# A change to a kernel

A Trainium2 kernel in raw Bass. Each change is traced through the code before it is run; then its result is given, and at the end why.

## The inputs

From the reference program:

~~~python
D_MODEL = 1024
BATCH = 1
SEQ = 256
DEPTH = 1
N_BRANCH = 4
BRANCH_W = D_MODEL // 2
DN_HEADS = 4
DN_DK = BRANCH_W // DN_HEADS
DN_DV = BRANCH_W // DN_HEADS
DN_CHUNK = 64
CONV_W = 4
GM_GROUPS = 4
GM_CH = BRANCH_W // GM_GROUPS
GM_CHUNK = 128
SW_HEADS = 8
SW_KV_HEADS = 2
SW_HD = BRANCH_W // SW_HEADS
SW_WINDOW = 128
SW_BLOCK = 128
MEM_LEN = 256
XM_HEADS = 4
XM_HD = BRANCH_W // XM_HEADS
EPS = 1e-6
NEG_INF = -1e30
IN_SPLITS = [
    3 * BRANCH_W,
    BRANCH_W,
    DN_HEADS,
    DN_HEADS,
    2 * BRANCH_W,
    BRANCH_W,
    SW_HEADS * SW_HD,
    SW_KV_HEADS * SW_HD,
    SW_KV_HEADS * SW_HD,
    BRANCH_W,
    XM_HEADS * XM_HD,
    BRANCH_W,
    N_BRANCH * D_MODEL,
]
D_IN = sum(IN_SPLITS)
DEPTH_2 = 2
N_MIXERS = 2
RMS_EPS = 1e-6
FFN_HIDDEN = 2816
Q_BLOCK = 128
NEG = -1e30
MLA_HEADS = 16
MLA_Q_LORA = 384
MLA_KV_LORA = 256
MLA_NOPE = 64
MLA_ROPE = 32
MLA_V = 64
ROPE_THETA = 10000.0
NSA_HEADS = 16
NSA_GROUPS = 4
NSA_QK = 64
NSA_V = 64
def setup_inputs(seed=0):
    out = dict(first_inputs(seed))
    for name, value in second_inputs(seed + 1).items():
        if name != "x":
            out[name + "_2"] = value
    return out
def setup_inputs(seed=0):
    import zlib
    import numpy as np
    out = dict(_drawn_inputs(seed))
    spreads = {}
    factors = {'norm_mem': 5.956,
     'sinks': 6.086,
     'ffn_norm_a_2': 8.0,
     'mix_norm_2': 8.0,
     'ffn_norm_b_2': 8.0,
     'final_norm_2': 32.648,
     'mla_q_norm_2': 8.0,
     'mla_kv_norm_2': 8.0,
     'nsa_cmp_pos_k_2': 22.44,
     'nsa_cmp_pos_v_2': 30.912,
     'rel_bias_2': 4.884}
    for name, (base, spread) in spreads.items():
        noise = np.random.default_rng([zlib.crc32(name.encode()), seed]).standard_normal(out[name].shape)
        drawn = base * np.exp(spread * noise) if base else spread * noise
        out[name] = __import__('jax').numpy.asarray(drawn.astype(out[name].dtype))
    for name, factor in factors.items():
        out[name] = (out[name] * factor).astype(out[name].dtype)
    return out
~~~

## The kernel

This version passes the check below. Parts that the changes do not touch are left out, as marked.

~~~python
import numpy as np
from contextlib import ExitStack
import concourse.bass as bass
from concourse import mybir
F32 = mybir.dt.float32
F32R = mybir.dt.float32r
ALU = mybir.AluOpType
ACT = mybir.ActivationFunctionType
AX = mybir.AxisListType
P = 128
S = 256
TT = S // P
D = 1024
KC = D // P
TW = 2048
CW = TW // KC
SLOTS = 3
EPS = 1e-6
NEG = -1e30
FFN = 2816
FT = FFN // CW
BW = 512
NBR = 4
DN_H = 4
SW_H, SW_KV, SW_D, SW_WIN = 8, 2, 64, 128
XM_H = 4
MLA_H, MLA_QL, MLA_KVL, MLA_N, MLA_R, MLA_V = 16, 384, 256, 64, 32, 64
NSA_H, NSA_G, NSA_D = 16, 4, 64
NSA_R = NSA_H // NSA_G
CMP_L, CMP_ST = 32, 16
NCMP = (S - CMP_L) // CMP_ST + 1
BUCKETS = 32
PAIRS = TT * DN_H
# ... lines 34 to 40 left out
        for half in range(2):
# ... lines 42 to 51 left out
def ffn_names(f):
    t = [f"f{f}g0", f"f{f}u0"]
    for i in range(1, FT):
        t += [f"f{f}g{i}", f"f{f}u{i}", f"f{f}d{i - 1}"]
    return t + [f"f{f}d{FT - 1}"]
PLAN = plan()
USED = {"ba": KC * P, "ng": KC * P, "uq0": 1536, "uq1": 1536, "uq2": 1536, "uq3": 1536}
TILE = {n: i for i, n in enumerate(PLAN)}
NT = len(PLAN)
PLAIN = [n for n in PLAN if n[0] not in "fu" and n[:4] != "gate" and n != "pad"]
UNIT = {n: i for i, n in enumerate(PLAIN)}
VEC = {}
# ... lines 64 to 68 left out
NVEC = _at
ROW = {}
# ... lines 71 to 74 left out
NROW = _at
LEVELS = 7
CON = {}
# ... lines 78 to 82 left out
NCON = _at
def constants():
# ... lines 85 to 87 left out
    def put(name, a):
        con[:, CON[name]:CON[name] + a.shape[1]] = a
# ... lines 90 to 97 left out
    half = MLA_R // 2
# ... lines 99 to 101 left out
    rope[64:96] = np.tile(np.cos(ang), (2, 1))
# ... lines 103 to 118 left out
def lay_out(a):
    def cols(w, c0, n=CW):
        k = w.shape[0] // P
        return w[:, c0:c0 + n].reshape(k, P, n).transpose(1, 0, 2).reshape(P, k * n)
    def narrow(w, c0, n):
        return cols(np.concatenate([w[:, c0:c0 + n], np.zeros((D, P - n), np.float32)], axis=1), 0, P)
# ... lines 125 to 138 left out
    def put(name, t):
        stream[TILE[name], :, :t.shape[1]] = t
# ... lines 141 to 170 left out
    last = np.concatenate([win_m[:, 512:640], np.zeros((D, 64), np.float32), rope, rope[:, 16:],
                           rope[:, :16]], axis=1)
# ... lines 173 to 192 left out
    for name, v in (("onorm", a["dn_norm"][0]), ("gmn", a["gm_norm"][0]), ("bs", a["spatial_b"][0].reshape(-1)),
                    ("dtb", np.tile(a["dt_bias"][0], TT)), ("alog", np.tile(a["a_log"][0], TT)),
# ... lines 195 to 213 left out
def build(nc, A, out):
    ctx = ExitStack()
    with ctx:
        def sb(name, shape, dt=F32):
            return ctx.enter_context(nc.sbuf_tensor(name, shape, dt))
        def sem(name):
            return ctx.enter_context(nc.semaphore(name))
        raw = [sb(f"raw{i}", [P, TW]) for i in range(SLOTS)]
        high = [sb(f"high{i}", [P, TW], F32R) for i in range(SLOTS)]
        low = [sb(f"low{i}", [P, TW], F32R) for i in range(SLOTS)]
        x = sb("x", [P, TT, D])
        xs = sb("xs", [P, TT, D])
        nth = sb("nth", [P, KC, S], F32R)
        ntl = sb("ntl", [P, KC, S], F32R)
        vec = sb("vec", [P, NVEC])
        row = sb("row", [P, NROW])
        con = sb("con", [P, NCON])
        small = sb("small", [P, 1000])
        SCR = 14336
        scr = sb("scr", [P, SCR])
        with nc.sbuf_tensor("yth", [P, NBR, 4, S], F32R) as yth, \
                nc.sbuf_tensor("ytl", [P, NBR, 4, S], F32R) as ytl:
            pass
        hth = sb("hth", [P, 2, S], F32R)
        htl = sb("htl", [P, 2, S], F32R)
        late = sb("late", [P, 7168])
        ps = [ctx.enter_context(nc.psum_tensor(f"ps{i}", [P, 512], F32)) for i in range(8)]
        line = nc.dram_tensor("bias_by_distance", (NSA_H, 2 * S), F32).ap()
        def carve(memory, sizes, base=0):
            got, at = {}, base
            for name, size in sizes:
                got[name] = memory[:, at:at + size]
                at += size
            assert at <= memory.shape[1], (at, sizes)
            return got
        def c_(name, w):
            return con[:, CON[name]:CON[name] + w]
        ident, upto, before, ones = (c_(n, P) for n in ("ident", "upto", "before", "ones"))
        causal, window = c_("causal", 256), c_("window", 256)
        used_small = [0]
        def tiny(w):
            used_small[0] += w
            assert used_small[0] <= 1000
            return small[:, used_small[0] - w:used_small[0]]
        def r3(ap, a):
            return ap.rearrange("p (a b) -> p a b", a=a)
        def vcol(name, c):
            return vec[:, VEC[name] + c:VEC[name] + c + 1]
        def rowof(name, w):
            return row[:, ROW[name]:ROW[name] + w]
        at_buf = carve(scr, [("s", 1024), ("p", 1024)])
        at_s = [at_buf["s"][:, 0:512], at_buf["s"][:, 512:1024], xs[:, 0, 0:512]]
        at_p = [at_buf["p"][:, 512 * i:512 * i + 512] for i in range(2)]
        xm = carve(scr, [("k", 1024), ("v", 1024), ("q", 1024), ("z", 1024), ("y", 1024)], 2048)
        sw = carve(scr, [("q", 1024), ("k", 1024), ("v", 256), ("z", 1024), ("y", 1024)], 7168)
        gm = carve(scr, [("u", 1024), ("z", 1024), ("v", 1024), ("w", 512), ("wt", 512), ("sq", 1024)], 2048)
        dn = carve(scr, [("cin", 3108), ("cact", 3072), ("tok", 3072), ("kb", 1024), ("rw", 512),
                         ("kt", 1024), ("qt", 1024), ("qgt", 512), ("kd", 512)])
        mg = carve(scr, [("sg", 2048), ("prod", 2048), ("m", 2048), ("o", 2048), ("post", 1024)])
        ff = carve(scr, [("sg", 512), ("h", 512)])
        ml = carve(scr, [("buf", 2048), ("q", 4096), ("k", 4096), ("v", 2048), ("y", 2048)])
        mlc = carve(late, [("c", 1280), ("rot", 512), ("kr", 512)])
        ns = carve(scr, [("buf", 2048), ("q", 2048), ("ks", 2048), ("vs", 512), ("vw", 512), ("xk", 1024),
                         ("xv", 1024), ("bias", 4096)])
        ns_xk_at = 2048 + 2048 + 2048 + 512 + 512
        ns["kw"] = scr[:, ns_xk_at:ns_xk_at + 2048]
        nl = carve(late, [("w1", 4096), ("y", 2048), ("vc", 1024)])
        nt_ = carve(late, [("hot", 512), ("tbl", 16), ("line", 512)], 4096)
        sems = {}
        def s_(name):
            if name not in sems:
                sems[name] = ctx.enter_context(nc.semaphore(name))
            return sems[name]
        raw_here = [s_(f"raw_here{i}") for i in range(SLOTS)]
        w_high, w_low, w_used = s_("w_high"), s_("w_low"), s_("w_used")
        bank_done = [s_("bank_done0"), s_("bank_done1")]
        def val(base, i):
            return base if i is None else i[0] * i[1] + base
        def by(i, step):
            return None if i is None else (i, step)
        def split_high(act, t, i=None):
            act.wait_ge(raw_here[t % SLOTS], val(16 * (t // SLOTS + 1), by(i, 16)))
            if t >= SLOTS:
                act.wait_ge(w_used, val(t - SLOTS + 1, by(i, SLOTS)))
            n = TW if i is not None else USED.get(PLAN[t], TW)
            nc.scalar.activation(high[t % SLOTS][:, 0:n], raw[t % SLOTS][:, 0:n], ACT.Copy).then_inc(w_high, 1)
        def split_low(dve, t, i=None):
            dve.wait_ge(w_high, val(t + 1, by(i, SLOTS)))
            n = TW if i is not None else USED.get(PLAN[t], TW)
            nc.vector.tensor_tensor(low[t % SLOTS][:, 0:n], raw[t % SLOTS][:, 0:n],
                                    high[t % SLOTS][:, 0:n].bitcast(F32), ALU.subtract).then_inc(w_low, 1)
        def plain_free(name):
            return UNIT[name] // 2
        def bank_of(name):
            return 4 + UNIT[name] % 2
        class Chain:
            def __init__(self, eng, name):
                self.eng, self.sem, self.n = eng, s_(name), 0
            def mark(self, ins):
                ins.then_inc(self.sem, 1)
                self.n += 1
            def link(self, ins):
                self.mark(ins)
                self.eng.wait_ge(self.sem, self.n)
            def join(self):
                self.eng.wait_ge(self.sem, self.n)
        as3 = lambda ap, n: ap.rearrange("p (t c) -> p t c", t=n)
        TURNS = {
# ... lines 322 to 337 left out
        def turn_banks(name):
            n = TURNS[name][1]
            return [(b, turn_at[name] + b + 1, range(2 * b, min(2 * b + 2, n))) for b in range((n + 1) // 2)]
        def pe_turn(pe, name, waits={}):
            src = TURNS[name][0]
            for b, count, chunks in turn_banks(name):
                if b in waits:
                    pe.wait_ge(*waits[b])
                for c in chunks:
                    for t in range(TT):
                        at = 256 * (c - 2 * b) + P * t
                        last = nc.tensor.transpose(ps[b][:, at:at + P], src[:, t, P * c:P * c + P], ident)
                last.then_inc(turned, 1)
# ... lines 351 to 378 left out
        def turn_done(name):
            return turn_at[name] + len(turn_banks(name))
        x_ready = s_("x_ready")
        UPDATES = ["post", "ffn0", "mla", "ffn1", "ffn2", "nsa", "ffn3"]
        NORM_OF = {"f0": "post", "mx0": "ffn0", "f1": "mla", "f2": "ffn1", "mx1": "ffn2", "f3": "nsa",
                   "final": "ffn3"}
        def updated(name, t=TT - 1):
            return TT * UPDATES.index(name) + t + 1
        NORMS = ["mem", "pre", "post", "f0", "mx0", "f1", "f2", "mx1", "f3", "final"]
# ... lines 388 to 394 left out
        norm_sum, norm_mean, norm_root, norm_scaled = (s_(n) for n in ("norm_sum", "norm_mean", "norm_root",
                                                                      "norm_scaled"))
        def act_norm(act, name):
            src = norm_src.get(name, x)
            for t in range(TT):
                if name == "mem":
                    act.wait_ge(mem_here[t], 16)
                if name == "pre":
                    act.wait_ge(x_here, 16)
                if name in NORM_OF:
                    act.wait_ge(x_ready, updated(NORM_OF[name], t))
                nc.scalar.activation(xs[:, t, :], src[:, t, :], ACT.Square,
                                     accum_out=norm_ss[name][:, t:t + 1]).then_inc(norm_sum, 1)
        def pool_norm(pool, name):
            n = NORMS.index(name)
            for t in range(TT):
                pool.wait_ge(norm_sum, TT * n + t + 1)
                nc.gpsimd.tensor_scalar(norm_ms[name][:, t:t + 1], norm_ss[name][:, t:t + 1], 1.0 / D, EPS, ALU.mult,
                                        ALU.add).then_inc(norm_mean, 1)
                pool.wait_ge(norm_mean, TT * n + t + 1)
                nc.gpsimd.tensor_tensor(norm_rs[name][:, t:t + 1], norm_ms[name][:, t:t + 1], power[:, 0:1],
                                        ALU.pow).then_inc(norm_root, 1)
        def dve_norm(dve, name, gain=None, tiles=range(TT)):
            n = NORMS.index(name)
            src = norm_src.get(name, x)
            for t in tiles:
                dve.wait_ge(norm_root, TT * n + t + 1)
                root = norm_rs[name][:, t:t + 1]
                if gain is None:
                    ins = nc.vector.tensor_scalar(xs[:, t, :], src[:, t, :], root, None, ALU.mult)
                else:
                    ins = nc.vector.scalar_tensor_tensor(out=xs[:, t, :], in0=src[:, t, :], scalar=root, in1=gain,
                                                         op0=ALU.mult, op1=ALU.mult)
                ins.then_inc(norm_scaled, 1)
        def pe_norm(pe, name):
            n = NORMS.index(name)
            for t in range(TT):
                pe.wait_ge(norm_scaled, TT * n + t + 1)
                for b, _, chunks in turn_banks(name):
                    for c in chunks:
                        at = 256 * (c - 2 * b) + P * t
                        last = nc.tensor.transpose(ps[b][:, at:at + P], xs[:, t, P * c:P * c + P], ident)
                    if t == TT - 1:
                        last.then_inc(turned, 1)
        def split_product(out_, stat, mov, first, last):
            nc.tensor.matmul(out_, stat[0], mov[0], start=first, stop=False, skip_group_check=True)
            nc.tensor.matmul(out_, stat[0], mov[1], start=False, stop=False, skip_group_check=True)
            return nc.tensor.matmul(out_, stat[1], mov[0], start=False, stop=last, skip_group_check=True)
        def slot(t, k, w):
            return [h[t % SLOTS][:, 0:k * w].rearrange("p (k w) -> p k w", k=k) for h in (high, low)]
        def weights_here(pe, t, i=None):
            pe.wait_ge(w_low, val(t + 1, by(i, SLOTS)))
        def turned_chunk(pe, name, k):
            if isinstance(name, dict):
                if k in name:
                    pe.wait_ge(*name[k])
            elif name is not None and k % 2 == 0:
                pe.wait_ge(turn_low, turn_at[name] + k // 2 + 1)
        def by_feature(out_, wt, col, act_, ks, k0=0, pe=None, after=None):
            for k in range(ks):
                turned_chunk(pe, after, k)
                last = split_product(out_, [w[:, k, col:col + P] for w in wt],
                                     [a[:, k0 + k, :] for a in act_], k == 0, k == ks - 1)
            return last
        def by_token(out_, wt, col, n, act_, ks, t, k0=0, pe=None, after=None):
            for k in range(ks):
                turned_chunk(pe, after, k)
                last = split_product(out_, [a[:, k0 + k, P * t:P * t + P] for a in act_],
                                     [w[:, k, col:col + n] for w in wt], k == 0, k == ks - 1)
            return last
        NT_ = (nth, ntl)
        def pe_plain(pe, name, kind, after=None):
            t, out_ = TILE[name], ps[bank_of(name)]
            weights_here(pe, t)
# ... lines 469 to 487 left out
            else:
                last = by_feature(out_[:, 0:S], slot(t, KC, P), 0, NT_, KC)
            last.then_inc(w_used, 1)
        def read_bank(eng, name):
            eng.wait_ge(w_used, TILE[name] + 1)
            return ps[bank_of(name)]
        def bank_read(name, ins):
            ins.then_inc(bank_done[UNIT[name] % 2], 1)
        def wait_bank(eng, name):
            eng.wait_ge(bank_done[UNIT[name] % 2], UNIT[name] // 2 + 1)
        def padded(k, g, odd):
            return k[:, S * (2 * g + odd):S * (2 * g + odd) + S]
        UNITS = []
# ... lines 501 to 525 left out
        RING = 6
        at_mx, at_nm, at_sum, at_inv, at_sinkexp = ([tiny(TT) for _ in range(RING)] for _ in range(5))
        neg_sink = tiny(SW_H)
        def cols_of(u, t):
            return slice(0, 256) if t == 1 else slice(256, 384 if u["causal"] else 512)
        def pe_units(pe, first, n):
            def scores(a):
                u = UNITS[a]
                if a >= 2:
                    pe.wait_ge(at_max if u["causal"] and UNITS[a - 2]["causal"] else at_exp, a - 1)
                for t in (1, 0):
                    c = cols_of(u, t)
                    last = nc.tensor.matmul(ps[a % 2][:, c], u["q"][:, P * t:P * t + P],
                                            u["k"][:, 0:c.stop - c.start], start=True, stop=True)
                last.then_inc(at_scored, 1)
            def turn_probs(a):
                u = UNITS[a]
                pe.wait_ge(at_exp, a + 1)
                if a >= 2:
                    pe.wait_ge(at_copied[a % 2], a // 2)
                for c in range(0, cols_of(u, 0).stop, P):
                    last = nc.tensor.transpose(ps[2 + a % 2][:, c:c + P], at_s[a % 3][:, c:c + P], ident)
                last.then_inc(at_turned, 1)
# ... lines 549 to 569 left out
        def copy_probs(eng, a):
            w = cols_of(UNITS[a], 0).stop
            eng.wait_ge(at_turned, a + 1)
            if a >= 2:
                eng.wait_ge(at_out, a - 1)
            if a % 2 == 0:
                ins = nc.scalar.activation(at_p[0][:, 0:w], ps[2][:, 0:w], ACT.Copy)
            else:
                ins = nc.scalar.activation(at_p[1][:, 0:w], ps[3][:, 0:w], ACT.Copy)
            ins.then_inc(at_copied[a % 2], 1)
        def act_units(act, first, n, sinks=False):
            for a in range(first, first + n + 2):
                if a - 2 >= first:
                    copy_probs(act, a - 2)
                if a < first + n:
# ... lines 585 to 598 left out
                    last.then_inc(at_exp, 1)
        def dve_units(dve, ch, first, n, evac, sinks=False):
            for a in range(first, first + n + 4):
                if a < first + n:
# ... lines 603 to 631 left out
        def bc(ap, n):
            return ap.unsqueeze(2).broadcast_to([ap.shape[0], ap.shape[1], n])
        def rep(ap, n):
            return ap.unsqueeze(1).broadcast_to([ap.shape[0], n, ap.shape[1]])
# ... lines 636 to 639 left out
        def act_step(act, name):
            if TILE[name] + 2 < NT:
                split_high(act, TILE[name] + 2)
        def dve_step(dve, name):
            if TILE[name] + 2 < NT:
                split_low(dve, TILE[name] + 2)
# ... lines 646 to 682 left out
        DN_TURNS = [
# ... lines 684 to 690 left out
            def evac(a, o, inv):
                h = a - first
                for t in range(TT):
                    c = slice(d * h, d * h + d)
                    if z is None:
                        last = nc.vector.tensor_scalar(y[:, t, c], o[:, d * t:d * t + d], inv[:, t:t + 1], None,
                                                       ALU.mult)
                    else:
                        last = nc.vector.scalar_tensor_tensor(out=y[:, t, c], in0=o[:, d * t:d * t + d],
                                                              scalar=inv[:, t:t + 1], in1=z[:, t, c],
                                                              op0=ALU.mult, op1=ALU.mult)
                return last
            return evac
        ff_gate, ff_h, ff_hhigh, ff_hlow, ff_tile0 = (s_("ff_" + n) for n in ("gate", "h", "hhigh", "hlow",
                                                                           "tile0"))
        def pe_ffn(pe, f):
            tb = TILE[f"f{f}g0"]
            n0 = FT * f
            def gate(t, c, i=None, after=None):
                weights_here(pe, t, i)
                if c > 0:
                    pe.wait_ge(ff_gate, val(c, by(i, 1)))
                for j in range(2):
                    last = by_feature(ps[4][:, S * j:S * j + S], slot(t, KC, CW), P * j, NT_, KC, 0, pe,
                                      None if j else after)
                last.then_inc(w_used, 1)
            def up(t, c, i=None):
                weights_here(pe, t, i)
                if c > 0:
                    pe.wait_ge(ff_h, val(c, by(i, 1)))
                for j in range(2):
                    last = by_feature(ps[5][:, S * j:S * j + S], slot(t, KC, CW), P * j, NT_, KC)
                last.then_inc(w_used, 1)
            def down(t, c, i=None, first=False, last_=False):
                weights_here(pe, t, i)
                pe.wait_ge(ff_hlow, val(c + 1, by(i, 1)))
                w = slot(t, 2, D)
                for tt in range(TT):
                    for half in range(2):
                        for j in range(2):
                            last = split_product(ps[2 * tt + half][:, :],
                                                 [h[:, j, P * tt:P * tt + P] for h in (hth, htl)],
                                                 [a[:, j, 512 * half:512 * half + 512] for a in w],
                                                 first and j == 0, last_ and j == 1)
                    if last_ and tt == 0:
                        last.then_inc(ff_tile0, 1)
                last.then_inc(w_used, 1)
            gate(tb, n0, after=f"f{f}")
            up(tb + 1, n0)
            gate(tb + 2, n0 + 1)
            up(tb + 3, n0 + 1)
            down(tb + 4, n0, first=True)
            with pe.Fori(0, FT - 2) as i:
                gate(tb + 5, n0 + 2, i)
                up(tb + 6, n0 + 2, i)
                down(tb + 7, n0 + 1, i)
            down(tb + 3 * FT - 1, n0 + FT - 1, last_=True)
        def act_ffn(act, f):
            tb = TILE[f"f{f}g0"]
            n0 = FT * f
            def gated(t, c, i=None):
                act.wait_ge(w_used, val(t + 1, by(i, SLOTS)))
                if c > 0:
                    act.wait_ge(ff_h, val(c, by(i, 1)))
                nc.scalar.activation(ff["sg"], ps[4][:, :], ACT.Silu).then_inc(ff_gate, 1)
            def rounded(t_down_before, c, i=None):
                act.wait_ge(ff_h, val(c + 1, by(i, 1)))
                if t_down_before is not None:
                    act.wait_ge(w_used, val(t_down_before + 1, by(i, SLOTS)))
                nc.scalar.activation(hth[:, :, :], r3(ff["h"], 2), ACT.Copy).then_inc(ff_hhigh, 1)
            split_high(act, tb + 2)
            gated(tb, n0)
            split_high(act, tb + 3)
            split_high(act, tb + 4)
            rounded(None, n0)
            gated(tb + 2, n0 + 1)
            split_high(act, tb + 5)
            split_high(act, tb + 6)
            rounded(tb + 4, n0 + 1)
            with act.Fori(0, FT - 2) as i:
                split_high(act, tb + 7, i)
                gated(tb + 5, n0 + 2, i)
                split_high(act, tb + 8, i)
                split_high(act, tb + 9, i)
                rounded(tb + 7, n0 + 2, i)
            if tb + 3 * FT + 1 < NT:
                split_high(act, tb + 3 * FT + 1)
        def dve_ffn(dve, f):
            tb = TILE[f"f{f}g0"]
            n0 = FT * f
            def hidden(t, c, i=None):
                dve.wait_ge(w_used, val(t + 1, by(i, SLOTS)))
                dve.wait_ge(ff_gate, val(c + 1, by(i, 1)))
                if c > 0:
                    dve.wait_ge(ff_hlow, val(c, by(i, 1)))
                nc.vector.tensor_tensor(ff["h"], ff["sg"], ps[5][:, :], ALU.mult).then_inc(ff_h, 1)
            def rest(c, i=None):
                dve.wait_ge(ff_hhigh, val(c + 1, by(i, 1)))
                nc.vector.tensor_tensor(htl[:, :, :], r3(ff["h"], 2), hth[:, :, :].bitcast(F32), ALU.subtract)\
                    .then_inc(ff_hlow, 1)
            split_low(dve, tb + 2)
            split_low(dve, tb + 3)
            hidden(tb + 1, n0)
            split_low(dve, tb + 4)
            rest(n0)
            split_low(dve, tb + 5)
            hidden(tb + 3, n0 + 1)
            split_low(dve, tb + 6)
            rest(n0 + 1)
            with dve.Fori(0, FT - 2) as i:
                split_low(dve, tb + 7, i)
                split_low(dve, tb + 8, i)
                hidden(tb + 6, n0 + 2, i)
                split_low(dve, tb + 9, i)
                rest(n0 + 2, i)
            if tb + 3 * FT + 1 < NT:
                split_low(dve, tb + 3 * FT + 1)
            for tt in range(TT):
                if tt == 0:
                    dve.wait_ge(ff_tile0, f + 1)
                else:
                    dve.wait_ge(w_used, tb + 3 * FT)
                for half in range(2):
                    xo = x[:, tt, 512 * half:512 * half + 512]
                    last = nc.vector.scalar_tensor_tensor(out=xo, in0=ps[2 * tt + half][:, :], scalar=0.5,
                                                          in1=xo, op0=ALU.mult, op1=ALU.add)
                last.then_inc(x_ready, 1)
        mg_sig, mg_mul, mg_add, mg_high, mg_low, mg_post = (
            s_("mg_" + n) for n in ("sig", "mul", "add", "high", "low", "post"))
        MB = TILE["gate000"]
        MERGED = [(0, 4, 1), (4, 6, 2), (6, 8, 3)]
        def pe_merge_gates(pe, n, half, i=None):
            for g in range(2):
                t = MB + 6 * n + 3 * half + g
                pe.wait_ge(w_low, val(t + 1, by(i, 6)))
                q = 4 * n + 2 * half + g
                if q >= 2:
                    pe.wait_ge(mg_sig, val(q - 1, by(i, 4)))
                for j in range(2):
                    last = by_feature(ps[4 + g][:, S * j:S * j + S], slot(t, KC, CW), P * j, NT_, KC)
                last.then_inc(w_used, 1)
        def pe_merge_up(pe, n, half, i=None):
            t = MB + 6 * n + 3 * half + 2
            pe.wait_ge(w_low, val(t + 1, by(i, 6)))
            u = 2 * (2 * n + half)
            if u >= 2:
                pe.wait_ge(mg_mul, val(u, by(i, 4)))
            ys = (yth[:, n, :, :], ytl[:, n, :, :]) if i is None else \
                tuple(y[:, bass.ds(i + n, 1), :, :].rearrange("p o k s -> p (o k) s") for y in (yth, ytl))
            for c in range(4):
                last = by_feature(ps[c // 2][:, S * (c % 2):S * (c % 2) + S], slot(t, 4, 512), P * c, ys, 4)
            last.then_inc(w_used, 1)
        def act_merge_branch(act, n, i=None):
            for half in range(2):
                for g in range(2):
                    t = MB + 6 * n + 3 * half + g
                    if i is not None or half + g:
                        merge_split_high(act, t + 2, i)
                    act.wait_ge(w_used, val(t + 1, by(i, 6)))
                    if n > 0:
                        act.wait_ge(mg_mul, val(4 * (n - 1) + 2 * half + g + 1, by(i, 4)))
                    nc.scalar.activation(mg["sg"][:, 1024 * half + 512 * g:1024 * half + 512 * g + 512],
                                         ps[4 + g][:, :], ACT.Sigmoid).then_inc(mg_sig, 1)
                merge_split_high(act, MB + 6 * n + 3 * half + 4, i)
        def merge_split_high(act, t, i):
            act.wait_ge(raw_here[t % SLOTS], val(16 * (t // SLOTS + 1), by(i, 32)))
            act.wait_ge(w_used, val(t - SLOTS + 1, by(i, 6)))
            nc.scalar.activation(high[t % SLOTS][:], raw[t % SLOTS][:], ACT.Copy).then_inc(w_high, 1)
        def merge_split_low(dve, t, i):
            dve.wait_ge(w_high, val(t + 1, by(i, 6)))
            nc.vector.tensor_tensor(low[t % SLOTS][:], raw[t % SLOTS][:], high[t % SLOTS][:].bitcast(F32),
                                    ALU.subtract).then_inc(w_low, 1)
        def dve_merge_branch(dve, n, i=None):
            for half in range(2):
# ... lines 865 to 868 left out
                merge_split_low(dve, t + 4, i)
                dve.wait_ge(w_used, val(t + 3, by(i, 6)))
                for b in range(2):
                    q = 4 * n + 2 * half + b
                    c = slice(1024 * half + 512 * b, 1024 * half + 512 * b + 512)
                    dve.wait_ge(mg_sig, val(q + 1, by(i, 4)))
                    if n > 0:
                        dve.wait_ge(mg_add, val(4 * (n - 1) + 2 * half + b + 1, by(i, 4)))
                    nc.vector.tensor_tensor(mg["prod"][:, c], ps[b][:, :], mg["sg"][:, c], ALU.mult)\
                        .then_inc(mg_mul, 1)
                    dve.wait_ge(mg_mul, val(q + 1, by(i, 4)))
                    if n == 0 and i is None:
                        ins = nc.vector.tensor_copy(mg["m"][:, c], mg["prod"][:, c])
# ... lines 882 to 884 left out
        (ml_ss, ml_ms, ml_rs, ml_cs, ml_q, ml_qa, ml_qd, ml_ka, ml_kd, ml_va, ml_vd, ml_krd, ml_zero) = (
            s_("ml_" + n) for n in ("ss", "ms", "rs", "cs", "q", "qa", "qd", "ka", "kd", "va",
                                    "vd", "krd", "zero"))
        def uq_here(eng, j, b):
            if b:
                eng.wait_ge(w_used, TILE[f"uq{j}"] + 1)
            else:
                eng.wait_ge(ml_q, j + 1)
        m_ss, m_ms, m_rs = tiny(4), tiny(4), tiny(4)
        mc = as3(mlc["c"], TT)
        MLC = [(t, c) for c in (slice(0, MLA_QL), slice(MLA_QL, MLA_QL + MLA_KVL)) for t in range(TT)]
# ... lines 896 to 919 left out
        BIAS_ROWS = BUCKETS + 1
        def doubled(dst, bank, c_dst):
            src = r3(bank, 2)
            d = dst.rearrange("p (c g two s) -> p g two c s", c=c_dst // 2, g=2, two=2)
            for g in range(2):
                for half in range(2):
                    yield d[64 * half:64 * half + 64, g, half], src[64 * g:64 * g + 64]
        block = ctx.enter_context(nc.Block())
        @block.sync
        def _(sp):
# ... lines 930 to 939 left out
            with sp.Fori(1, (NT - 1) // SLOTS) as i:
                for c in range(SLOTS):
                    tile = sp.snap(i * SLOTS + c)
                    sp.wait_ge(w_low, i * SLOTS + (c - SLOTS + 1))
                    sp.dma_start(raw[c][:], A["stream"][bass.ds(tile, 1)].rearrange("o p w -> (o p) w"))\
                        .then_inc(raw_here[c], 16)
            t = NT - 1
            sp.wait_ge(w_low, t - SLOTS + 1)
            sp.dma_start(raw[t % SLOTS][:], A["stream"][t]).then_inc(raw_here[t % SLOTS], 16)
            for t in range(TT):
                sp.wait_ge(norm_scaled, TT * NORMS.index("final") + t + 1)
# ... lines 951 to 953 left out
        def _(pool):
# ... lines 955 to 963 left out
            pool.wait_ge(gm_sum, TT)
            nc.gpsimd.tensor_scalar(gm_ms, gm_ss, 1.0 / BW, EPS, ALU.mult, ALU.add).then_inc(gm_mean, 1)
            pool.wait_ge(gm_mean, 1)
            nc.gpsimd.tensor_tensor(gm_rs, gm_ms, power[:, 0:TT], ALU.pow).then_inc(gm_root, 1)
            pool.wait_ge(gm_low, 1)
            nc.gpsimd.memset(cin[:, :, 0:3], 0.0).then_inc(dn_zeroed, 1)
            pool.wait_ge(dn_sum, 2)
            nc.gpsimd.tensor_scalar(d_ms, d_ss, 1.0, EPS, ALU.mult, ALU.add).then_inc(dn_mean, 1)
            pool.wait_ge(dn_mean, 1)
            nc.gpsimd.tensor_tensor(d_rs, d_ms, power, ALU.pow).then_inc(dn_root, 1)
            pool.wait_ge(dn_osum, 1)
            nc.gpsimd.tensor_scalar(d_om, d_os, 1.0 / P, EPS, ALU.mult, ALU.add).then_inc(dn_omean, 1)
            pool.wait_ge(dn_omean, 1)
            nc.gpsimd.tensor_tensor(d_or, d_om, power[:, 0:PAIRS], ALU.pow).then_inc(dn_oroot, 1)
# ... lines 978 to 981 left out
            pool.wait_ge(norm_root, TT * (NORMS.index("f0") + 1))
            nc.gpsimd.memset(scr[96:128, 2048:2048 + 2 * MLA_H * S], 0.0).then_inc(ml_zero, 1)
            pool.wait_ge(ml_zero, 1)
            pool_norm(pool, "mx0")
            for n, w in enumerate((MLA_QL, MLA_KVL)):
                c = slice(TT * n, TT * n + TT)
                pool.wait_ge(ml_ss, TT * n + TT)
                nc.gpsimd.tensor_scalar(m_ms[:, c], m_ss[:, c], 1.0 / w, EPS, ALU.mult, ALU.add).then_inc(ml_ms, 1)
                pool.wait_ge(ml_ms, n + 1)
                nc.gpsimd.tensor_tensor(m_rs[:, c], m_ms[:, c], power[:, 0:TT], ALU.pow).then_inc(ml_rs, 1)
# ... lines 992 to 1286 left out
                last = nc.vector.tensor_tensor(pair(gm["wt"], g), pair(ps[0], g), upto, ALU.mult)
# ... lines 1288 to 1387 left out
            def mask_level(l):
                for b in range(2):
                    if l >= 2:
                        dve.wait_ge(dn_p, 2 * (l - 2) + b + 1)
                    c = slice(512 * b, 512 * b + 512)
                    nc.vector.tensor_tensor(r3(d_Lms[l % 2][:, c], 4), r3(d_L[:, c], 4),
                                            rep(d_level[:, l, :], 4), ALU.mult).then_inc(dn_lm, 1)
# ... lines 1395 to 1455 left out
            def rotate(bank, n, dst):
                a = mrot[:, 0:n * S]
                ch.link(nc.vector.tensor_tensor(r3(a, n)[64:128], r3(bank, n)[64:128], rep(rope_[64:128], n),
                                                ALU.mult))
                return nc.vector.tensor_tensor(dst, r3(a, n)[64:96], r3(a, n)[96:128], ALU.add)
# ... lines 1461 to 1490 left out
            def add_to_x(names):
                for j, name in enumerate(names):
                    dve_step(dve, name)
                    xo = x[:, :, CW * j:CW * j + CW]
                    bank_read(name, nc.vector.tensor_tensor(xo, xo, r3(read_bank(dve, name), TT), ALU.add))
                wait_bank(dve, names[-2])
                wait_bank(dve, names[-1])
                nc.vector.tensor_copy(mark_col, one_col).then_inc(x_ready, TT)
# ... lines 1499 to 1521 left out
            def double_keys(name, dst):
                for o_, i_ in doubled(dst, read_bank(dve, name), NSA_G):
                    ins = nc.vector.tensor_copy(o_, i_)
                bank_read(name, ins)
# ... lines 1526 to 1581 left out
            def nsa_evac(a, o, inv):
                h, branch = (a - NSA0) % NSA_H, 1 + (a - NSA0) // NSA_H
                ch.link(nc.vector.tensor_tensor(n_ag[a % 2], inv, gate3[:, :, h, branch], ALU.mult))
                if a - NSA0 >= NSA_H:
                    dve.wait_ge(at_read, a - NSA_H + 1)
                for t in range(TT):
                    yo = ny[:, t, 64 * h:64 * h + 64]
                    last = nc.vector.scalar_tensor_tensor(out=yo, in0=o[:, 64 * t:64 * t + 64],
                                                          scalar=n_ag[a % 2][:, t:t + 1], in1=yo, op0=ALU.mult,
                                                          op1=ALU.add)
                return last
# ... lines 1593 to 1602 left out
        def _(pe):
# ... lines 1604 to 1758 left out
            for j in range(4):
# ... lines 1760 to 1763 left out
                for b in range(2):
# ... lines 1765 to 1767 left out
                    for c in range(2):
                        last = by_feature(ps[2 * (j % 2) + b][:, S * c:S * c + S], slot(t, 3, 512), P * (2 * b + c),
                                          NT_, 3, 0, pe, None if j + b + c else "mlc")
                    last.then_inc(w_used if b else ml_q, 1)
            for name in ("mlain2", "mlain0", "mlain1"):
                wait_bank(pe, name)
            t = TILE["uk"]
            weights_here(pe, t)
            for c in range(8):
                last = by_feature(ps[4 + c // 2][:, S * (c % 2):S * (c % 2) + S], slot(t, 2, D), P * c, NT_, 2, 3)
            last.then_inc(w_used, 1)
            t = TILE["uv"]
            weights_here(pe, t)
            pe.wait_ge(ml_qa, 8)
            pe.wait_ge(ml_qd, 8)
            for n in range(4):
                last = by_token(ps[n][:, :], slot(t, 2, D), 512 * (n % 2), 512, NT_, 2, n // 2, 3)
            last.then_inc(w_used, 1)
            pe.wait_ge(ml_va, 2)
            pe.wait_ge(ml_vd, 2)
# ... lines 1788 to 1796 left out
            pe_norm(pe, "f1")
            pe_ffn(pe, 1)
            def position_part(m):
                for j in range(CMP_L // 2):
                    last = nc.tensor.matmul(ps[5][:, m:m + 1], w1s[:, m, j, :], poss[:, m, j:j + 1], start=j == 0,
                                            stop=j == CMP_L // 2 - 1)
                last.then_inc(ns_posed, 1)
            pe.wait_ge(ns_tbl, 32)
            pe.wait_ge(ns_w1, 48)
            tbl = nt_["tbl"][0:BIAS_ROWS, 0:NSA_H]
            nc.tensor.matmul(ps[6][0:NSA_H, :], tbl, nt_["hot"][0:BIAS_ROWS, :], start=True, stop=True)\
                .then_inc(ns_line, 1)
            pe.wait_ge(ff_h, 2 * FT)
            position_part(0)
            pe_norm(pe, "f2")
            pe.wait_ge(ns_pos, 1)
            pe_ffn(pe, 2)
            pe.wait_ge(ff_h, 3 * FT)
            position_part(1)
            pe_norm(pe, "mx1")
            pe.wait_ge(ns_pos, 2)
            pe_plain(pe, "nkc", "F", "mx1")
            for name in ("nvc", "nq0", "ng", "nq1", "nq2", "nq3"):
                pe_plain(pe, name, "N" if name == "ng" else "F")
            wait_bank(pe, "ng")
            for t in range(TT):
# ... lines 1823 to 1843 left out
            pe.wait_ge(ns_kcd, 1)
            pe.wait_ge(ns_linec, 1)
            for name in ("nq2", "nq3"):
                wait_bank(pe, name)
# ... lines 1848 to 1883 left out
def kernel(**inputs):
    import concourse.bacc as bacc
    from concourse.bass_utils import run_bass_kernel_spmd as run
    arrays = lay_out({k: np.asarray(v) for k, v in inputs.items()})
    nc = bacc.Bacc("TRN2", target_bir_lowering=False, num_devices=1)
    A = {k: nc.dram_tensor(f"in_{k}", v.shape, F32, kind="ExternalInput").ap() for k, v in arrays.items()}
    out = nc.dram_tensor("out", (P, TT, D), F32, kind="ExternalOutput").ap()
    build(nc, A, out)
    r = run(nc, [{f"in_{k}": v for k, v in arrays.items()}], core_ids=[0])
    y = r.results[0]["out"]
    return np.ascontiguousarray(np.asarray(y).transpose(1, 0, 2)).reshape(1, S, D)
~~~

## The check

Each version is built for the chip and then run in the instruction-level simulator with its race detector on. The run must end, and the outputs must be finite and agree with the reference within bounds. A version can fail by a data race, a semaphore race, a deadlock, NaN or inf, wrong values, a read of memory that it has not written, or a refusal by the build. The simulator fills memory that was never written with NaN and refuses most reads of bytes that still belong to an earlier tile. The race detector takes semaphore waits and drains, with what follows from them, as order. Queue order serves between TensorE's matmuls and transposes, except in the row-tile case below; on another engine it does not order a compute instruction's write after an earlier compute instruction's read, whatever the distance. It also counts as data races, when nothing orders them, two engines on one PSUM bank and 32-partition quadrant, reads included; two matmuls from different row tiles of one tiling mode into one bank and quadrant; and two Pool instructions in which different Q7 cores both read or both write the same 16 partitions, the cores being counted from each operand's start partition. A wait on an engine's compute instruction covers its earlier compute instructions. Most reads of SBUF or PSUM bytes last written under another tensor's name are refused, padding included.

## Change 1, to the kernel above

~~~diff
--- before.py
+++ after.py
@@ -223,8 +223,8 @@
         low = [sb(f"low{i}", [P, TW], F32R) for i in range(SLOTS)]
         x = sb("x", [P, TT, D])
         xs = sb("xs", [P, TT, D])
-        nth = sb("nth", [P, KC, S], F32R)
-        ntl = sb("ntl", [P, KC, S], F32R)
+        nt = sb("nt", [P, 2, KC, S], F32R)
+        nth, ntl = nt[:, 0], nt[:, 1]
         vec = sb("vec", [P, NVEC])
         row = sb("row", [P, NROW])
         con = sb("con", [P, NCON])
@@ -237,7 +237,10 @@
         hth = sb("hth", [P, 2, S], F32R)
         htl = sb("htl", [P, 2, S], F32R)
         late = sb("late", [P, 7168])
-        ps = [ctx.enter_context(nc.psum_tensor(f"ps{i}", [P, 512], F32)) for i in range(8)]
+        ps = [ctx.enter_context(nc.psum_tensor(f"ps{i}", [P, 512], F32)) for i in range(4)]
+        gate_ps = ctx.enter_context(nc.psum_tensor("ps4", [P, 1024], F32))
+        up_ps = ctx.enter_context(nc.psum_tensor("ps6", [P, 1024], F32))
+        ps += [b[:, 512 * i:512 * i + 512] for b in (gate_ps, up_ps) for i in range(2)]
         line = nc.dram_tensor("bias_by_distance", (NSA_H, 2 * S), F32).ap()
         def carve(memory, sizes, base=0):
             got, at = {}, base
@@ -270,7 +273,7 @@
         dn = carve(scr, [("cin", 3108), ("cact", 3072), ("tok", 3072), ("kb", 1024), ("rw", 512),
                          ("kt", 1024), ("qt", 1024), ("qgt", 512), ("kd", 512)])
         mg = carve(scr, [("sg", 2048), ("prod", 2048), ("m", 2048), ("o", 2048), ("post", 1024)])
-        ff = carve(scr, [("sg", 512), ("h", 512)])
+        ff = carve(scr, [("sg", 512), ("h", 512), ("g", 512), ("u", 512), ("gx", 512), ("ux", 512)])
         ml = carve(scr, [("buf", 2048), ("q", 4096), ("k", 4096), ("v", 2048), ("y", 2048)])
         mlc = carve(late, [("c", 1280), ("rot", 512), ("kr", 512)])
         ns = carve(scr, [("buf", 2048), ("q", 2048), ("ks", 2048), ("vs", 512), ("vw", 512), ("xk", 1024),
@@ -455,6 +458,14 @@
                 turned_chunk(pe, after, k)
                 last = split_product(out_, [w[:, k, col:col + P] for w in wt],
                                      [a[:, k0 + k, :] for a in act_], k == 0, k == ks - 1)
+            return last
+        def by_feature_wide(bank, wt, col, pe, after):
+            for k in range(KC):
+                turned_chunk(pe, after, k)
+                nc.tensor.matmul(r3(bank, 2), wt[0][:, k, col:col + P], nt[:, :, k, :], start=k == 0, stop=False,
+                                 skip_group_check=True)
+                last = nc.tensor.matmul(bank[:, S:2 * S], wt[1][:, k, col:col + P], nth[:, k, :], start=False,
+                                        stop=k == KC - 1, skip_group_check=True)
             return last
         def by_token(out_, wt, col, n, act_, ks, t, k0=0, pe=None, after=None):
             for k in range(ks):
@@ -701,25 +712,27 @@
                                                               op0=ALU.mult, op1=ALU.mult)
                 return last
             return evac
-        ff_gate, ff_h, ff_hhigh, ff_hlow, ff_tile0 = (s_("ff_" + n) for n in ("gate", "h", "hhigh", "hlow",
-                                                                           "tile0"))
+        ff_gcross, ff_ucross, ff_gsum, ff_usum, ff_gate, ff_h, ff_hhigh, ff_hlow, ff_tile0 = (
+            s_("ff_" + n) for n in ("gcross", "ucross", "gsum", "usum", "gate", "h", "hhigh", "hlow", "tile0"))
+        def halves(banks):
+            b = banks.rearrange("p (j half s) -> p j half s", j=2, half=2)
+            return b[:, :, 0, :], b[:, :, 1, :]
         def pe_ffn(pe, f):
             tb = TILE[f"f{f}g0"]
             n0 = FT * f
             def gate(t, c, i=None, after=None):
                 weights_here(pe, t, i)
                 if c > 0:
-                    pe.wait_ge(ff_gate, val(c, by(i, 1)))
+                    pe.wait_ge(ff_gsum, val(c, by(i, 1)))
                 for j in range(2):
-                    last = by_feature(ps[4][:, S * j:S * j + S], slot(t, KC, CW), P * j, NT_, KC, 0, pe,
-                                      None if j else after)
+                    last = by_feature_wide(ps[4 + j], slot(t, KC, CW), P * j, pe, None if j else after)
                 last.then_inc(w_used, 1)
             def up(t, c, i=None):
                 weights_here(pe, t, i)
                 if c > 0:
-                    pe.wait_ge(ff_h, val(c, by(i, 1)))
+                    pe.wait_ge(ff_usum, val(c, by(i, 1)))
                 for j in range(2):
-                    last = by_feature(ps[5][:, S * j:S * j + S], slot(t, KC, CW), P * j, NT_, KC)
+                    last = by_feature_wide(ps[6 + j], slot(t, KC, CW), P * j, pe, None)
                 last.then_inc(w_used, 1)
             def down(t, c, i=None, first=False, last_=False):
                 weights_here(pe, t, i)
@@ -748,29 +761,45 @@
         def act_ffn(act, f):
             tb = TILE[f"f{f}g0"]
             n0 = FT * f
-            def gated(t, c, i=None):
+            def gate_cross(t, c, i=None):
                 act.wait_ge(w_used, val(t + 1, by(i, SLOTS)))
                 if c > 0:
+                    act.wait_ge(ff_gsum, val(c, by(i, 1)))
+                nc.scalar.activation(r3(ff["gx"], 2), halves(gate_ps)[1], ACT.Copy).then_inc(ff_gcross, 1)
+            def up_cross(t, c, i=None):
+                act.wait_ge(w_used, val(t + 1, by(i, SLOTS)))
+                if c > 0:
+                    act.wait_ge(ff_usum, val(c, by(i, 1)))
+                nc.scalar.activation(r3(ff["ux"], 2), halves(up_ps)[1], ACT.Copy).then_inc(ff_ucross, 1)
+            def gated(c, i=None):
+                act.wait_ge(ff_gsum, val(c + 1, by(i, 1)))
+                if c > 0:
                     act.wait_ge(ff_h, val(c, by(i, 1)))
-                nc.scalar.activation(ff["sg"], ps[4][:, :], ACT.Silu).then_inc(ff_gate, 1)
+                nc.scalar.activation(ff["sg"], ff["g"], ACT.Silu).then_inc(ff_gate, 1)
             def rounded(t_down_before, c, i=None):
                 act.wait_ge(ff_h, val(c + 1, by(i, 1)))
                 if t_down_before is not None:
                     act.wait_ge(w_used, val(t_down_before + 1, by(i, SLOTS)))
                 nc.scalar.activation(hth[:, :, :], r3(ff["h"], 2), ACT.Copy).then_inc(ff_hhigh, 1)
             split_high(act, tb + 2)
-            gated(tb, n0)
+            gate_cross(tb, n0)
+            gated(n0)
             split_high(act, tb + 3)
+            up_cross(tb + 1, n0)
             split_high(act, tb + 4)
             rounded(None, n0)
-            gated(tb + 2, n0 + 1)
+            gate_cross(tb + 2, n0 + 1)
+            gated(n0 + 1)
             split_high(act, tb + 5)
+            up_cross(tb + 3, n0 + 1)
             split_high(act, tb + 6)
             rounded(tb + 4, n0 + 1)
             with act.Fori(0, FT - 2) as i:
                 split_high(act, tb + 7, i)
-                gated(tb + 5, n0 + 2, i)
+                gate_cross(tb + 5, n0 + 2, i)
+                gated(n0 + 2, i)
                 split_high(act, tb + 8, i)
+                up_cross(tb + 6, n0 + 2, i)
                 split_high(act, tb + 9, i)
                 rounded(tb + 7, n0 + 2, i)
             if tb + 3 * FT + 1 < NT:
@@ -778,29 +807,41 @@
         def dve_ffn(dve, f):
             tb = TILE[f"f{f}g0"]
             n0 = FT * f
-            def hidden(t, c, i=None):
-                dve.wait_ge(w_used, val(t + 1, by(i, SLOTS)))
+            def gate_sum(c, i=None):
+                dve.wait_ge(ff_gcross, val(c + 1, by(i, 1)))
+                if c > 0:
+                    dve.wait_ge(ff_gate, val(c, by(i, 1)))
+                nc.vector.tensor_tensor(r3(ff["g"], 2), halves(gate_ps)[0], r3(ff["gx"], 2), ALU.add).then_inc(ff_gsum, 1)
+            def hidden(c, i=None):
+                dve.wait_ge(ff_ucross, val(c + 1, by(i, 1)))
+                if c > 0:
+                    dve.wait_ge(ff_h, val(c, by(i, 1)))
+                nc.vector.tensor_tensor(r3(ff["u"], 2), halves(up_ps)[0], r3(ff["ux"], 2), ALU.add).then_inc(ff_usum, 1)
                 dve.wait_ge(ff_gate, val(c + 1, by(i, 1)))
+                dve.wait_ge(ff_usum, val(c + 1, by(i, 1)))
                 if c > 0:
                     dve.wait_ge(ff_hlow, val(c, by(i, 1)))
-                nc.vector.tensor_tensor(ff["h"], ff["sg"], ps[5][:, :], ALU.mult).then_inc(ff_h, 1)
+                nc.vector.tensor_tensor(ff["h"], ff["sg"], ff["u"], ALU.mult).then_inc(ff_h, 1)
             def rest(c, i=None):
                 dve.wait_ge(ff_hhigh, val(c + 1, by(i, 1)))
                 nc.vector.tensor_tensor(htl[:, :, :], r3(ff["h"], 2), hth[:, :, :].bitcast(F32), ALU.subtract)\
                     .then_inc(ff_hlow, 1)
             split_low(dve, tb + 2)
+            gate_sum(n0)
             split_low(dve, tb + 3)
-            hidden(tb + 1, n0)
+            hidden(n0)
             split_low(dve, tb + 4)
             rest(n0)
+            gate_sum(n0 + 1)
             split_low(dve, tb + 5)
-            hidden(tb + 3, n0 + 1)
+            hidden(n0 + 1)
             split_low(dve, tb + 6)
             rest(n0 + 1)
             with dve.Fori(0, FT - 2) as i:
                 split_low(dve, tb + 7, i)
+                gate_sum(n0 + 2, i)
                 split_low(dve, tb + 8, i)
-                hidden(tb + 6, n0 + 2, i)
+                hidden(n0 + 2, i)
                 split_low(dve, tb + 9, i)
                 rest(n0 + 2, i)
             if tb + 3 * FT + 1 < NT:
@@ -1803,13 +1844,14 @@
                 last.then_inc(ns_posed, 1)
             pe.wait_ge(ns_tbl, 32)
             pe.wait_ge(ns_w1, 48)
+            pe.wait_ge(ff_h, 2 * FT)
             tbl = nt_["tbl"][0:BIAS_ROWS, 0:NSA_H]
             nc.tensor.matmul(ps[6][0:NSA_H, :], tbl, nt_["hot"][0:BIAS_ROWS, :], start=True, stop=True)\
                 .then_inc(ns_line, 1)
-            pe.wait_ge(ff_h, 2 * FT)
             position_part(0)
             pe_norm(pe, "f2")
             pe.wait_ge(ns_pos, 1)
+            pe.wait_ge(ns_linec, 1)
             pe_ffn(pe, 2)
             pe.wait_ge(ff_h, 3 * FT)
             position_part(1)
~~~

### Trace

1. Hunks in order.
 - `nt` [P, 2, KC, S] F32R replaces `nth` and `ntl`, which become views of it.
 - PSUM: four one-bank tensors, then "ps4" and "ps6" of [P, 1024]; `ps[4..7]` become slices of them.
 - `ff` grows from 1024 to 3072 columns of `scr`: `g`, `u`, `gx`, `ux`.
 - `by_feature_wide`: two matmuls per k, a 512-column one and a 256-column one.
 - Semaphores `ff_gcross`, `ff_ucross`, `ff_gsum`, `ff_usum` are new, as is the view helper `halves`.
 - `pe_ffn`: gate goes to banks 4 and 5, up to banks 6 and 7, with waits on the sums.
 - `act_ffn`: `gate_cross`, `up_cross`, and a `gated` that reads SBUF.
 - `dve_ffn`: `gate_sum`, and a `hidden` with an added sum.
 - PE around ffn 2: `ff_h >= 2 * FT` moves before the `ps[6]` matmul, and `ns_linec >= 1` is added before `pe_ffn(pe, 2)`.

2. Do `nt` and the slices keep their sizes? `nt` has 2*8*256 = 4096 elements per partition, the same as the two tensors of 2048 together. `nt[:, 0]` is [P, 8, 256], so `a[:, k0 + k, :]` still selects [P, 256]. PSUM is 4 banks + 2 + 2 = 8. `ps[5]` is columns 512:1024 of "ps4", exactly the second bank, so no matmul output crosses a bank.

3. Is the wide product right? At k = 0, `r3(bank, 2)` is [P, 2, 256] and `nt[:, :, 0, :]` is [P, 2, 256]. The left half gets Wh*Nh and the right half Wh*Nl. `start` clears the bank's bits, and the write sets all 512 columns. The second matmul, with `start=False`, therefore adds Wl*Nh to the right half. At k = 3 both add. At k = 7 the right half receives `stop=True` and the left never does. The Trainium skill's PSUM page says `last_mm` behaves as 0x0, and both calls carry `skip_group_check=True`. Left plus right is the former three-term product. 512 moving columns is the permitted maximum.

4. Do `halves` views match? `gate_ps` splits into j (2), half (2), s (256). Half 1 goes to `gx` as [P, 2, 256], and half 0 is added to it into `g`. The DVE add has one PSUM input and one SBUF input, which is legal. `g` comes out as j-major 512 columns, matching `r3(ff["h"], 2)` later.

5. Is there a PSUM conflict between ACT, DVE and PE? For c = 0, PE finishes gate and increments `w_used`; ACT waits `w_used >= t + 1`, reads half 1 and increments `ff_gcross` to 1. DVE waits for 1, reads half 0 and increments `ff_gsum` to 1. PE's gate for c = 1 waits `ff_gsum >= 1`. In a middle trip, i = 4 of f = 0, c = 6: PE waits `ff_gsum >= 6`. In the last, i = 8, c = 10: it waits for 10. The up banks follow the same pattern with `ff_usum`. All accesses of one bank are in a chain.

6. Are the small buffers protected within the FFN? ACT rewrites `gx` after `ff_gsum >= c`, the reader of it. DVE rewrites `g` after `ff_gate >= c`, the Silu that reads it. `u` is rewritten after `ff_h >= c`. `ux` is rewritten after `ff_usum >= c`. The read of `u` waits `ff_usum >= c + 1`, and `sg` is rewritten after `ff_h >= c`. These close.

7. Can the new order of waits hang? ACT: split tb+2, `gate_cross`, `gated` waiting for `ff_gsum` 1. DVE: split tb+2, `gate_sum`. DVE needs only the cross, already issued before `gated`. Then ACT splits tb+3, does `up_cross`, splits tb+4 (which needs tile tb+1 used), and DVE splits tb+3, runs `hidden`, splits tb+4, runs `rest`. `rounded` waits for `ff_h` 1, which needs only earlier ACT work. In the loop's first trip, gate tb+5 needs split tb+5 and `ff_gsum` n0+2, both issued in the prologue. No cycle appears.

8. What else lives in `scr` while `ff` is live? The carve gives sg 0:512, h 512:1024, g 1024:1536, u 1536:2048, gx 2048:2560, ux 2560:3072. Before, ff ended at 1024. `ml` has buf 0:2048 and q 2048:6144, k 6144:10240. Pool contains:
 `pool.wait_ge(norm_root, TT * (NORMS.index("f0") + 1))`
 `nc.gpsimd.memset(scr[96:128, 2048:2048 + 2 * MLA_H * S], 0.0).then_inc(ml_zero, 1)`.
 The memset covers partitions 96 to 127, columns 2048 to 10239. That includes all of `gx` and `ux` on those partitions.

9. When does that memset run against ffn 0? NORMS.index("f0") is 3, so the wait is `norm_root >= 8`, met when the root of norm f0's second tile is ready. That is the norm in front of `pe_ffn(pe, 0)`. Pool then starts the memset with nothing else to wait for, and `pool_norm(pool, "mx0")` comes after it.
 On the other side, ACT writes `gx` in `gate_cross(tb, n0)` after `w_used >= tb + 1`. That follows `norm_scaled`, which follows the same `norm_root` value 8. Both accesses descend from the root, but neither follows the other. In the printed FFN code no wait names `ml_zero`: PE waits on `w_low`, `ff_gsum`, `ff_usum`, `ff_hlow` and turn counts; ACT on `raw_here`, `w_used`, `ff_gsum`, `ff_usum`, `ff_h`; DVE on `w_high`, `w_used`, crosses, `ff_gate`, `ff_h`, `ff_usum`, `ff_hhigh`, `ff_hlow` and `ff_tile0`.
 Could the left-out dve_turn or act_turn contain such a wait? Nothing printed points to one, and the only visible wait on it is Pool's own. The memset's position after the f0 root was safe because `ff` ended at 1024. Now two engines write the same bytes unordered, and DVE's `gate_sum` reads `gx` against the memset too.

10. Does it harm values as well? If the memset ends before the last trip, `gx` and `ux` leave nonzero data in partitions 96 to 127 of `q`'s first 1024 columns, which were to stay zero for MLA. If it lands between a cross and its sum, the correction is lost. Either is downstream of the race.

11. Is the moved PE wait sound? `ff_h >= 2 * FT` before the matmul to `ps[6]` covers the last read of bank 6 by `up_cross` and `hidden` in ffn 1. `ns_linec >= 1` before ffn 2 protects bank 6 from the new up writes. The place that increments `ns_linec` is left out, so whether it precedes ffn 2 on its engine cannot be settled; it would in any case be met after ffn 0.

12. Weighing: the wide matmul, the chains and the banks hold. The overlap of `gx` and `ux` with Pool's zeroing of `scr[96:128, 2048:]` is unordered on every schedule and is met in the first FFN, ahead of the wrong MLA rows and of any doubt over `ns_linec`. The forecast is a data race in SBUF between Pool's memset and ACT's write of `gx`.

Verdict before the run: it fails with a data race (chance of passing: 4 in 100).

### Result

The version failed with a data race.

~~~text
RaceCondition: Single-core race (core 0)
WRITE(scr) without proper synchronization with prior op WRITE(scr) which is Pool instruction #35, but this WRITE is only synchronized with Pool instructions through #34.
Prior Instruction I-162 :  PL Memset wait:S[norm_root]>=8 out=[dt.float32@scr_set+1378304:[[14336, 32], [1, 8192]]] mode=Const constant=0  update:S[ml_zero]++1
Current Instruction I-753 : ACT Activation wait:S[w_used]>=57 out=[dt.float32@scr_set+2048:[[14336, 128], [1, 512]]] in=[dt.float32@ps4_set+256:[[1024, 128], [512, 2], [1, 256]], 0, 1, 0] func=ActivationFunctionType.Copy  update:S[ff_gcross]++1
~~~

## Trying a fix

Steps 8 and 9 found it: prior I-162 is Pool's memset behind `norm_root` >= 8, current I-753 is ACT's write of `gx` at +2048 behind `w_used` >= 57. `ux` overlaps likewise; a wait would still dirty zeroed rows, so both must stay below column 2048.

~~~diff
--- before.py
+++ after.py
@@ -274,5 +274,6 @@
                          ("kt", 1024), ("qt", 1024), ("qgt", 512), ("kd", 512)])
         mg = carve(scr, [("sg", 2048), ("prod", 2048), ("m", 2048), ("o", 2048), ("post", 1024)])
-        ff = carve(scr, [("sg", 512), ("h", 512), ("g", 512), ("u", 512), ("gx", 512), ("ux", 512)])
+        ff = carve(scr, [("sg", 512), ("h", 512), ("g", 512), ("u", 512)])
+        ff["gx"], ff["ux"] = ff["g"], ff["u"]
         ml = carve(scr, [("buf", 2048), ("q", 4096), ("k", 4096), ("v", 2048), ("y", 2048)])
         mlc = carve(late, [("c", 1280), ("rot", 512), ("kr", 512)])
~~~

`ff` ends at column 2048, below the memset, and both sums run in place. The new risk is ACT's rewriting `g` or `u` too early, but `rounded` for the previous chunk waited for `ff_h`, which follows the Silu and the product. What remains is that the left-out increment of `ns_linec` may come after ffn 2 and deadlock, or that left-out code uses the banks or columns 1024 to 2047. Passing is more likely than not. Chance of passing: 69 in 100.

The patched version passed the check.

The run confirms that the fault is cured; a chip did not run it. No wait is added, and only the separate buffers are given up. "both must stay below column 2048" is too strong: columns from 10240 also miss the memset, and Pool's memset could instead wait for ffn 0's last reads, since "a wait would still dirty zeroed rows" holds only for a wait on the FFN's side. The forecast's doubts about left-out code were guesses.

## Why change 1 failed

The deciding rule is the check's: queue position orders nothing across engines, and waits do. ACT's chain back to the f0 root does not reach an instruction that Pool issues later and whose semaphore no printed FFN line waits for. In the starting kernel `ff` ended at column 1024, so the memset touched none of it.

A chip has the hazard too: the Trainium skill's overview calls unsynced concurrent access to the same memory a real one. A late memset could erase part of a cross term; whether it would is timing, not run.

The trace in hindsight. The forecast was right. Steps 8 and 9 decided it, and both hold. Step 9 left dve_turn and act_turn open, being left out; the message closes that doubt, since ACT was synchronised only through Pool #34. Step 10, nonzero `q` rows spoiling MLA, rests on left-out use of `q` and `k` and was not run: the same memset also zeroes those partitions of `k`, so the products might still vanish. Step 11 left `ns_linec` open; the patched version keeps those waits and ended without a hang or race in the simulator.

To carry over. When a scratch carve grows inside a shared buffer, compare its new columns with every other access to them in the same phase, reads and early zeroing for a later phase included. Where either access is a write, look for a chain of waits that orders the two, and check that the order keeps the values still needed.
